# Adaptive-norm layer with retention heads, RWKV heads and an output projection

A Trainium2 kernel in Tile, and a series of changes to it. Each change is traced through the code, then its result is given.

The kernel streams weight blocks through `raw`, `hi` and `lo` tiles, and TensorE multiplies each split block as three products, mostly into PSUM accumulators of tag `acc`. `go` walks the list of blocks and, between groups of three matmuls, `tick` steps Python generators that trace the RWKV chunk recurrence, the retention heads, the modulation and the output steps. A cost model held in `clk` decides in which order generator steps enter the code, and `flag`, `wait` and `drain` order them where one generator needs another. Short-lived PSUM results use the three `tp` banks, the recurrence uses the two `ch` banks, and SBUF work tiles share slots by tag. Semaphores between engines and the release of slots follow from each tile's recorded reads and writes.

## The inputs

The reference program's inputs, by name, type and shape:

~~~text
x_prompt: float32 [1, 256, 2048]
x_sample: float32 [8, 4, 2048]
c_prompt: float32 [1, 2048]
c_sample: float32 [8, 2048]
state_ret: float32 [1, 8, 8, 256, 256]
state_rwkv: float32 [1, 8, 32, 64, 64]
state_shift: float32 [1, 8, 2048]
norm_w: float32 [1, 2048]
w_ada: float32 [1, 2048, 6144]
b_ada: float32 [1, 6144]
w_in: float32 [1, 2048, 16576]
mu_shift: float32 [1, 6336]
w0_decay: float32 [1, 2048]
w2_decay: float32 [1, 96, 2048]
a0: float32 [1, 2048]
a2: float32 [1, 96, 2048]
k_k: float32 [1, 2048]
k_a: float32 [1, 2048]
r_k: float32 [1, 32, 64]
ln_x_w: float32 [1, 2048]
ln_x_b: float32 [1, 2048]
w_out: float32 [1, 4096, 2048]
final_norm_w: float32 [2048]
~~~

## The kernel

This version passes the check below. Parts that the changes do not touch are left out, as marked.

~~~python
import math
from contextlib import ExitStack
import numpy as np
import concourse.bass as bass
import concourse.tile as tile
from concourse import mybir
from concourse._compat import with_exitstack
F32 = mybir.dt.float32
F32R = mybir.dt.float32r
AF = mybir.ActivationFunctionType
ALU = mybir.AluOpType
AX = mybir.AxisListType
PSUM = bass.MemoryType.PSUM
P = 128
D = 2048
KT = D // P
TP = 256
NB = 8
TS = 4
NS = NB * TS
NR = TP + NS
C_PREV = 0
C_PR = NB
C_SM = NB + TP
NH = NB + NR
RH = 8
WH = 32
LORA = 96
C_SHIFT = (8192, 10240, 12288)
C_RWG = 14336
C_LORA = 16384
CH = 32
HB = CH // 2
NC = TP // CH
LAMBDA = math.exp(-0.5)
def _consts():
# ... lines 37 to 45 left out
    pos = np.concatenate([np.arange(TP), np.tile(2048 + np.arange(TS), NB)]).astype(np.float32)
# ... lines 47 to 85 left out
CONSTS, CW = _consts()
CFIRST = CW["cos"][0]
GAM = [1.0 - 2.0 ** (-5.0 - h) for h in range(RH)]
# ... lines 89 to 96 left out
):
# ... lines 98 to 100 left out
    MUL, ADD, SUB = ALU.mult, ALU.add, ALU.subtract
    ctx.enter_context(tc.manual_schedule())
    cp = ctx.enter_context(tc.tile_pool(name="cp", bufs=1))
    wp = ctx.enter_context(tc.tile_pool(name="wp", bufs=1))
    pacc = ctx.enter_context(tc.tile_pool(name="pacc", bufs=3, space=PSUM))
    ptp = ctx.enter_context(tc.tile_pool(name="ptp", bufs=3, space=PSUM))
    pch = ctx.enter_context(tc.tile_pool(name="pch", bufs=2, space=PSUM))
    yp = ctx.enter_context(tc.tile_pool(name="yp", bufs=1))
    mx = ctx.enter_context(tc.tile_pool(name="mx", bufs=1))
    rw_ctx = ctx.enter_context(ExitStack())
    rwp = rw_ctx.enter_context(tc.tile_pool(name="rw", bufs=1))
    hp_ctx = ctx.enter_context(ExitStack())
    hp_ = hp_ctx.enter_context(tc.tile_pool(name="hp", bufs=1, side="right"))
    def tps(name):
        return ptp.tile([P, 512], F32, tag="tp", name=name)
    def mm(out, lhsT, rhs, start=True, stop=True):
        T.matmul(out, lhsT, rhs, start=start, stop=stop)
    def tt(eng, out, in0, in1, op):
        eng.tensor_tensor(out=out, in0=in0, in1=in1, op=op)
    def stt(out, in0, scalar, in1, op0, op1):
        V.scalar_tensor_tensor(out=out, in0=in0, scalar=scalar, in1=in1, op0=op0, op1=op1)
# ... lines 122 to 126 left out
    def act(out, in_, func, scale=1.0, bias=0.0):
        S.activation(out=out, in_=in_, func=func, bias=bias, scale=scale)
# ... lines 129 to 134 left out
    cst0 = cp.tile([P, CFIRST], F32, name="cst0")
    cst1 = cp.tile([P, CONSTS.shape[1] - CFIRST], F32, name="cst1")
    def K(name):
        o, n = CW[name]
        return cst0[:, o:o + n] if o < CFIRST else cst1[:, o - CFIRST:o - CFIRST + n]
    idn = K("ident")
    y = yp.tile([P, 32, NR], F32, name="y")
    yf = y.rearrange("p a b -> p (a b)")
    pt1 = cp.tile([P, P], F32, name="pt1")
    pt2 = cp.tile([P, 96], F32, name="pt2")
    der = cp.tile([P, 48 + 64], F32, name="der")
    modG = cp.tile([P, KT, 9], F32, name="modG")
    modS = rwp.tile([P, 32, 9], F32, tag="on", name="modS")
    cT = cp.tile([P, 9 * KT + 32], F32, name="cT")
    nhalf = cp.tile([P, 18], F32, name="nhalf")
    mul = cp.tile([LORA, 4], F32, name="mul")
    twd = cp.tile([LORA, NR], F32, name="twd")
    tad = cp.tile([LORA, NR], F32, name="tad")
    HS = rwp.tile([P, KT, 9], F32, tag="itmp", name="HS")
    Hhi = hp_.tile([P, KT, NH], F32R, name="Hhi")
    Hlo = hp_.tile([P, KT, NH], F32R, name="Hlo")
    class Ctx:
        def __init__(self):
            self.done, self.urgent, self.dep = {}, False, 0.0
        def ready(self):
            return max(self.done.values(), default=0.0)
    clk = {"PE": 0.0, "DVE": 0.0, "ACT": 0.0, "POOL": 0.0, "DMA": 0.0}
    cur = [Ctx()]
    LAT = 0.2
    SAME = 0.12
# ... lines 165 to 171 left out
    def free(ap):
        n = 1
        for d in ap.shape[1:]:
            n *= d
        return n
# ... lines 177 to 194 left out
    def c_act(name, a, k):
        return (free(k["out"] if "out" in k else a[0]) * 0.94 + 100) * 1e-3
    def c_pool(name, a, k):
        n = free(k["out"] if "out" in k else a[0])
        if k.get("op") == ALU.pow:
            pow_end[0] = max(clk["POOL"], cur[0].ready()) + n * 0.182
        return (n * (182 if k.get("op", k.get("op0")) == ALU.pow else 2.2) + 70) * 1e-3
    class Eng:
        def __init__(self, name, e, cost):
            self.name, self.e, self.cost = name, e, cost
        def __getattr__(self, n):
            f = getattr(self.e, n)
            def g(*a, **k):
                account(self.name, self.cost(n, a, k))
                return f(*a, **k)
            return g
    V, S = Eng("DVE", nc.vector, c_dve), Eng("ACT", nc.scalar, c_act)
    G, T = Eng("POOL", nc.gpsimd, c_pool), Eng("PE", nc.tensor, c_pe)
    active, flags = [], {}
    pow_end = [0.0]
    IY = 1
    SP = 99
    SPC = 1.2
    BM = 0.8
    PM = 1.5
    def pool_free():
        return max(clk["POOL"], pow_end[0] + PM)
    LIM = {"DVE": 2, "ACT": 2}
    EARLY = 0.4
    SOON = 1.5
    def spawn(gen, delay=0):
        active.append([gen, Ctx(), clk["PE"] + 0.7 * delay, None, None])
    THR = 0
    WIN = 3.4
    recent = []
    def load_of_pe():
        since = clk["PE"] - WIN
        while recent and recent[0][0] < since:
            recent.pop(0)
        return sum(c for _, c in recent) / WIN
    PART, CHAIN = "part", "chain"
    HOLD = 0.8
    def tick(all_=False, parted=False):
        held = []
        for item in sorted(active, key=lambda i: not i[1].urgent):
            now = clk["PE"]
            if not all_ and load_of_pe() < THR:
                break
            if max(item[1].ready(), item[2]) > now + EARLY:
                continue
            if not item[1].urgent and any(clk[e] > now + LIM[e] for e in LIM):
                continue
            if item[3] is not None:
                if item[4] is None:
                    item[4] = now
                held.append(item)
            else:
                step(item)
        if all_ or parted or len(held) > 1 or any(item[3] == CHAIN or clk["PE"] - item[4] >= HOLD for item in held):
            for item in held:
                step(item)
    def step(item):
        old, cur[0] = cur[0], item[1]
        item[4] = None
        try:
            item[3] = next(item[0])
        except StopIteration:
            active.remove(item)
        cur[0] = old
    def flag(name):
        flags[name] = cur[0].ready()
    def wait(*names):
        while not all(n in flags for n in names):
            yield
        cur[0].done["flag"] = max(flags[n] for n in names)
        yield
    def pace(us=0.7):
        cur[0].done["DMA"] = clk["PE"] + us
        yield
    def dma(us):
        clk["DMA"] = max(clk["DMA"], clk["PE"]) + us
        return clk["DMA"] + 2.2
    def drain(*names):
        n0 = 0
        while not all(n in flags for n in names):
            tick(True)
            clk["PE"] += 0.2
            n0 += 1
            assert n0 < 20000, (names, [(i[0].__name__, i[0].gi_frame.f_lineno) for i in active], sorted(map(str, flags)))
    RAW, SPL, AHEAD, GR = 6, 4, 3, 3
    blocks = []
    PB = 0.3
    VC = 1.0
    HOL = 0
    SLK = 1
    ADA_TAGS = ("b4", "vkt", "s0b", "s0b", "AR", "BKt", "SC", "BK", "UV", "XR")
    class Block:
        def __init__(self, src, slots, after=None, before=None, is_split=True, width=512):
            self.src, self.slots, self.after = src, slots, ({} if after is None else after)
            self.before, self.is_split, self.width = before, is_split, width
            self.raw = self.hi = self.lo = None
            self.step, self.free, self.ticks, self.tag, self.at = 0, 1e9, 1, None, (0, 2)
        def load(self):
            if self.tag is None:
                self.raw = wp.tile([P, 512], F32, tag="raw", name="raw", bufs=RAW)
            else:
                self.raw = mx.tile([P, 1024], F32, tag=self.tag, name="raw", bufs=ADA_TAGS.count(self.tag))
# ... lines 302 to 305 left out
        def prep(self, step, slack=False):
            self.step = step + 1
            if not self.is_split:
                return
            a = slice(0, self.width)
            old, cur[0] = cur[0], Ctx()
            if step == 0:
                self.hi = wp.tile([P, 512], F32R, tag="hi", name="whi", bufs=SPL)
                S.copy(self.hi[:, a], self.raw[:, a])
            else:
                self.lo = wp.tile([P, 512], F32R, tag="lo", name="wlo", bufs=SPL)
                pool = clk["DVE"] > clk["PE"] + VC and pool_free() < clk["PE"] + PB
                tt(G if pool else V, self.lo[:, a], self.raw[:, a], self.hi[:, a].bitcast(F32), SUB)
                self.free = cur[0].ready()
            cur[0] = old
    def wblocks(src, ncol, kgroups, widths, rhs, n, evacs, before=None, spare=None, kc=2, merge=True):
        accs = [None] * len(widths)
        out = []
        last = len(kgroups) - 1
        for ki, k0 in enumerate(kgroups):
            slots, after = [], {}
            blk = Block(src[k0 * P:(k0 + kc) * P], slots, after, before if ki == 0 else None, width=kc * ncol)
            mine = [[(blk, k0 + k2, j, k2, kind) for k2 in range(kc) for kind in (0, 1)] +
                    [(blk, k0 + k2, j, k2, 2) for k2 in range(kc)] for j in range(len(widths))]
            if len(widths) == 1:
                seq, blk.at = mine[0], (0, 2)
            elif ki == 0 and merge:
                held, seq, blk.at = mine[1], mine[0], (0, 1)
            elif ki == 1 and merge:
                seq, blk.at = mine[0] + held + mine[1], (4, 5)
            else:
                seq, blk.at = mine[0] + mine[1], (0, 2)
            def slot(part, ki=ki):
                for b, k, j, k2, kind in part:
                    w, o = widths[j], sum(widths[:j])
                    first = k == kgroups[0] and kind == 0
                    if first:
                        pool, tag = {"ch": (pch, "ch"), "tp": (ptp, "tp")}.get(spare[j] if spare else "", (pacc, "acc"))
                        accs[j] = pool.tile([P, 512], F32, tag=tag, name="acc2" if spare else "acc")
                    a = slice(k2 * ncol + o, k2 * ncol + o + w)
                    rh, rl = rhs(k)
                    mm(accs[j][:w, :n], (b.lo if kind == 2 else b.hi)[:, a], rl if kind == 1 else rh,
                       start=first, stop=(ki == last and k2 == kc - 1 and kind == 2))
            for i in range(0, len(seq), GR):
                slots.append(lambda part=seq[i:i + GR], slot=slot: slot(part))
            if ki == last:
                for j in range(len(widths)):
                    after[(3 * kc // GR) * (j + 1) - 1] = (lambda j=j: evacs(j, accs[j]))
            out.append(blk)
        return out
    loaded = [0]
    ring = {}
    def feed(n):
        while loaded[0] < n:
            b = blocks[loaded[0]]
            q, lim = ring.setdefault(b.tag, []), RAW if b.tag is None else ADA_TAGS.count(b.tag)
            if len(q) >= lim and q[-lim].free > clk["PE"] + HOL:
                break
            q.append(b)
            b.load()
            loaded[0] += 1
    def go(final=False):
        i = go.pos
        n = len(blocks)
        while i < n:
            if not final and i + 16 > n:
                break
            feed(n)
            b = blocks[i]
            while b.step < 2:
                b.prep(b.step)
            clk["PE"] = max(clk["PE"], b.there)
            if b.before:
                b.before()
            m = len(b.slots)
            for s in range(m):
                b.slots[s]()
                if s in b.after:
                    old, cur[0] = cur[0], Ctx()
                    cur[0].done["PE"] = clk["PE"] + LAT
                    b.after[s]()
                    cur[0] = old
                t, left = i + 1, AHEAD
                while t < n and (not blocks[t].is_split or blocks[t].step == 2):
                    left -= blocks[t].is_split
                    t += 1
                if (t < n and blocks[t].raw is not None and (left > 1 or left == 1 and s in b.at) and
                        blocks[t].there < clk["PE"] + SOON):
                    blocks[t].prep(blocks[t].step, left <= SLK)
                if s == m - 1:
                    b.free = min(b.free, clk["PE"] + LAT)
                feed(n)
                for _ in range(b.ticks):
                    tick(parted=not b.is_split)
            i += 1
        go.pos = i
    go.pos = 0
    ada_done, ada_tag = [], [0]
    def ada_blocks(n):
        out, box = [], {}
        per = 4 if n < 16 else 2
        nb = KT // per
        for kb in range(nb):
            blk = Block(w_ada[0, kb * per * P:(kb + 1) * per * P, n * 256:(n + 1) * 256], [], {}, None, False,
                        per * 256)
            if n < 16:
                blk.tag = ADA_TAGS[ada_tag[0] % len(ADA_TAGS)]
                ada_tag[0] += 1
            def slot(kb=kb, blk=blk):
                k0 = per * kb
                if k0 == 0 or per == 2 and kb % 2 == 0:
                    box["ps"] = tps("adaps")
                ps = box["ps"]
                for k in range(k0, k0 + per):
                    mm(ps[32 * (k % 4):32 * (k % 4) + 32, 0:256], cT[:, 9 * k:9 * k + 32],
                       blk.raw[:, (k - k0) * 256:(k - k0 + 1) * 256],
                       start=(k < 4 or per == 2), stop=(k >= KT - 4 or per == 2))
                old, cur[0] = cur[0], Ctx()
                cur[0].done["PE"] = clk["PE"] + LAT
                if kb == (1 if per == 2 else nb - 1):
                    if ada_done:
                        drain(ada_done[-1])
                    ada_done.append(("ada", n))
                    box["sb"] = mx.tile([P, 256], F32, tag="adasb", name="adasb")
                    S.copy(box["sb"], ps[:, 0:256])
                elif per == 2 and kb % 2 == 1:
                    tt(V, box["sb"], ps[:, 0:256], box["sb"], ADD)
                if kb == nb - 1:
                    spawn(fin(cur[0].ready()))
                cur[0] = old
            blk.slots.append(slot)
            blk.ticks = (kb % 2) if per == 2 else 4 if kb == nb - 1 else 0
            out.append(blk)
        def fin(t):
            cur[0].done["sb"] = t
            yield
            ps2 = tps("adat")
            for f in range(2):
                mm(ps2[:, 16 * f:16 * f + 9], box["sb"][:, f * P:(f + 1) * P], K("selada"))
            src = ps2[:, 0:32].rearrange("p (f i) -> p f i", f=2)[:, :, 0:9]
            bia = pt1[:, 2 * n:2 * n + 2].unsqueeze(2).to_broadcast([P, 2, 9])
            dst = modS[:, 2 * n:2 * n + 2, :] if n < 16 else modG[:, 2 * n - 32:2 * n - 30, :]
            if n // 8 == 1:
                stt(dst, src, 1.0, bia, ADD, ADD)
                nw = pt1[:, 48 + 2 * (n - 8):50 + 2 * (n - 8)].unsqueeze(2).to_broadcast([P, 2, 9])
                tt(V, dst, dst, nw, MUL)
            else:
                tt(V, dst, src, bia, ADD)
            flag(("ada", n))
        return out
    c9h = [mx.tile([9, 1024], F32, tag=t, name="c9") for t in ("AR", "BKt")]
# ... lines 457 to 463 left out
    pr1 = mx.tile([P, P], F32, tag="kf", name="pr1")
    pr2 = mx.tile([96, P], F32, tag="khi", name="pr2")
# ... lines 466 to 485 left out
    for i in range(2):
        th = mx.tile([9, 1024], F32, tag="SC", name="th")
# ... lines 488 to 498 left out
    st = cp.tile([P, 4], F32, name="st")
    st2 = cp.tile([P, 4], F32, name="st2")
    G.memset(st, 1.0)
    G.memset(st2, 1.0)
    for i, a in enumerate((xt[0], xt[1], xs)):
        n = a.shape[0]
        for hh, acc in enumerate((st, st2)):
            junk = mx.tile([P, 1024], F32, tag="BK" if hh else "UV", name="junk")
# ... lines 507 to 519 left out
    def hnorm(k):
# ... lines 521 to 526 left out
        hf = rwp.tile([P, NH], F32, tag="wc", name="hf", bufs=2)
# ... lines 528 to 547 left out
    def w_tile(name, tag="wc"):
        return rwp.tile([P, NH], F32, tag=tag, name=name, bufs=2)[:, 0:NR]
# ... lines 550 to 556 left out
    KG = tuple(range(0, KT, 2))
    def in_group(c0, shift, evacs, before=None, ncol=256, widths=(P, P), spare=None, merge=True):
        return wblocks(w_in[0, :, c0:c0 + ncol], ncol, KG, widths, shift_rhs if shift else plain_rhs,
                       NH if shift else NR, evacs, before, spare, merge=merge)
    def lora_evac(j, acc):
        dst = (twd, tad)[j]
# ... lines 563 to 568 left out
    for i in range(2):
        ep = rwp.tile([P, NC, 33], F32, name=f"ep{i}")
        es = rwp.tile([P, NB, 5], F32, name=f"es{i}")
        V.memset(ep[:, :, 0:1], 1.0)
        V.memset(es[:, :, 0:1], 1.0)
        eps_.append((ep, es))
    keep = rwp.tile([P, NR], F32, name="keep")
    V.memset(keep, 1.0)
    V.memset(keep[:, 0:TP:CH], 0.0)
    V.memset(keep[:, TP:NR:TS], 0.0)
    def shift_gen():
        for g in range(4):
            ps = tps("shp")
            for i in range(4):
                T.transpose(ps[0:9, i * P:(i + 1) * P], HS[:, 4 * g + i, :], idn)
            so = mx.tile([9, 512], F32, tag="b4", name="sho")
            S.copy(so, ps[0:9, :])
            yield
            store(out=shift_p[0, :, g * 512:(g + 1) * 512], in_=so[0:1, :])
            store(out=shift_s[0, :, g * 512:(g + 1) * 512], in_=so[1:9, :])
            yield
    def rwkv_blocks(q):
        f0 = 256 * q
        PT = [2 * q, 2 * q + 1]
        B = {"q": q}
# ... lines 594 to 599 left out
        def before():
            if q > 0:
                drain(("bk", q - 1))
            B["w2"] = w2 = rwp.tile([LORA, 2, 256], F32, tag="w2", name="w2")
            load(out=w2[:, 0, :], in_=w2_decay[0, :, f0:f0 + 256])
            load(out=w2[:, 1, :], in_=a2[0, :, f0:f0 + 256])
            B["w2t"] = clk["PE"] + 6.0
            B["em"] = rwp.tile([P, 2, NR], F32, tag="em", name="em")
            B["ta"] = rwp.tile([P, 2, NR], F32, tag="ta", name="ta")
            B["dec"] = [rwp.tile([P, 16], F32, tag=f"dec{p}", name="dec", bufs=2) for p in range(2)]
            spawn(lora_gen(), 4)
            spawn(main_gen())
        def load_state():
            spawn(state_gen())
        def state_gen():
# ... lines 615 to 617 left out
            for p in range(2):
                s0r = rwp.tile([P, NB, 2, 32], F32, tag=f"s0r{p}", name="s0r")
# ... lines 620 to 631 left out
        def evac(what):
            def f(j, acc):
                if what == "g":
                    silu2(sg[:, j, :], acc[:, :NR])
                else:
                    i = "rkv".index(what)
                    if what != "r" and j == 0:
                        if q > 0:
                            drain(("bps", q - 1))
                        B[what + "w"] = rwp.tile([P, 2, NR], F32, tag=what + "w", name=what + "w")
# ... lines 642 to 679 left out
        def main_gen():
# ... lines 681 to 700 left out
            AR = mx.tile([P, 2, 9, 2, CH], F32, tag="AR", name="AR")
# ... lines 702 to 715 left out
            for p in range(2):
                ep, es = eps_[p]
                tt(V, AR[:, p, 0:8, 1, :], c9(r[:, p, 0:TP]), ep[:, :, 1:33], MUL)
                tt(V, bb(AR[:, p, 8, 1, :]), bb(r[:, p, TP:NR]), es[:, :, 1:5], MUL)
                yield
            BK = mx.tile([P, 2, 9, 2, CH], F32, tag="BK", name="BK")
            for p in range(2):
                stt(BK[:, p, :, 0, :], c9(ta[:, p]), 0.5, c9(em[:, p]), MUL, MUL)
                tt(V, BK[:, p, :, 1, :], c9(kps[p]), c9(em[:, p]), MUL)
                yield
                stt(kps[p], r[:, p], rkc(p), kps[p], MUL, MUL)
            flag(("bk", q))
            BKt = mx.tile([P, 2, 9, 64], F32, tag="BKt", name="BKt")
            SC = mx.tile([P, 2, 9, 64], F32, tag="SC", name="SC")
            UV = mx.tile([P, 2, 9, 64], F32, tag="UV", name="UV")
            B.update(AR=AR, BKt=BKt, SC=SC, UV=UV)
            mk = K("mwkv")
            flat = lambda t: t.rearrange("p a t -> p (a t)")
            for p in range(2):
                yield PART
                for c0, c1, m0 in ((0, 8, 0), (8, 9, 64)):
                    scp = tps("scp")
                    for c in range(c0, c1):
                        for h in hs2:
                            mm(scp[h, 64 * (c - c0):64 * (c - c0) + 64], flat(BK[h, p, c]), flat(AR[h, p, c]))
                    n = c1 - c0
                    tt(V, SC[:, p, c0:c1, :], scp[:, 0:64 * n].rearrange("p (c t) -> p c t", t=64),
                       mk[:, m0:m0 + 64].unsqueeze(1).to_broadcast([P, n, 64]), MUL)
                yield from pace(SPC)
            B["zt"] = mx.tile([P, 1056], F32, tag="b4", name="zt")
            spawn(inv_gen(), 1)
            spawn(turn_gen(BK, BKt))
            yield from wait(("v", q))
            spawn(bonus_gen(kps))
            vw = B["vw"]
            for p in range(2):
                V.transpose(UV[:, p, :, 32:64], c9(vw[:, p, :]))
                yield
                for h in range(2):
                    S.copy(UV[quad(h, 1), p, :, 0:32], UV[quad(h, 0), p, :, 32:64])
                yield
            if q > 0:
                yield from wait(("xr", q - 1))
            XR = mx.tile([P, 2, 9, 64], F32, tag="XR", name="XR")
            B["XR"] = XR
            for p in range(2):
                yield PART
                for c0, c1 in ((0, 8), (8, 9)):
                    avp = tps("avp")
                    for c in range(c0, c1):
                        for h in hs2:
                            v = slice(h.start + 32, h.stop)
                            mm(avp[h, 64 * (c - c0):64 * (c - c0) + 64], SC[v, p, c, :], UV[v, p, c, :])
                    act(XR[:, p, c0:c1, :].rearrange("p c k -> p (c k)"), avp[:, 0:64 * (c1 - c0)], AF.Copy,
                        scale=K("amask"))
                yield from pace(SPC)
            yield from wait(("inv", q), ("bkt", q))
            B["s0"] = mx.tile([P, 2, NB, 64], F32, tag="b4", name="s0")
            B["xs"] = rwp.tile([P, 2, 64], F32, tag="MR", name="xs")
            for p in range(2):
                spawn(sample_gen(p), 2 + p)
            yield from chain_gen()
            yield from wait(("smp", q, 0), ("smp", q, 1), ("bps", q))
            yield from out_gen()
        def head_sum(src, dst, norm=False):
            hsum = rwp.tile([P, 2, 9], F32, tag="hsum", name="hsum")
            hsh = rwp.tile([P, 2, 9], F32, tag="hsh", name="hsh")
            for p in range(2):
                tq = rwp.tile([P, NR], F32, tag="tq", name="tq")
# ... lines 785 to 796 left out
        def bonus_gen(kps):
# ... lines 798 to 802 left out
            flag(("bps", q))
        def turn_gen(BK, BKt):
            for a in range(2):
                V.transpose(BKt[:, :, :, 32 * a:32 * a + 32], BK[:, :, :, a, :])
                yield
            for h in range(2):
                low, high = BKt[quad(h, 0), :, :, 32:64], BKt[quad(h, 1), :, :, 0:32]
                sw = B["zt"][96:128, 0:576].rearrange("t (p c k) -> t p c k", p=2, c=9)
                S.copy(sw, low)
                S.copy(low, high)
                S.copy(high, sw)
                yield
            flag(("bkt", q))
        def inv_gen():
            SC = B["SC"]
            cur[0].urgent = False
            zt = B["zt"]
            z = zt[0:32, 0:1024].rearrange("s (t b) -> s t b", b=32)
            xt_ = zt[64:96, 0:1024].rearrange("s (t b) -> s t b", b=32)
            xr_ = zt[0:32, 0:512].rearrange("t (s b) -> t s b", b=32)
            xbf = zt[32:64, 0:1024]
            x3 = xbf.rearrange("b (t s) -> b t s", s=CH)
            diag = zt[32:64].rearrange("b (a r) -> b a r", a=2)[:, :, 0:512].rearrange(
                "b a (t s) -> b a t s", s=CH)[:, :, :, 0:HB]
            itmp = rwp.tile([P, 256], F32, tag="itmp", name="itmp")
            for h in range(2):
                for p in range(2):
                    o = (2 * h + p) * 8
                    S.copy(z[:, :, o:o + 8].rearrange("s t c -> s c t"), SC[64 * h:64 * h + 32, p, 0:8, 0:CH])
            yield
            V.transpose(xbf, z.rearrange("s t b -> s (t b)"))
            V.memset(xbf[:, ::33], 1.0)
            G.memset(x3[:, HB:, 0:HB], 0.0)
            yield
            cur[0].dep = SAME
            for j in range(1, HB - 1):
                n = HB - 1 - j
                shape = [32, 2, n, j]
                tv = itmp[32:64, :2 * n * j].rearrange("b (a i s) -> b a i s", a=2, s=j)
                tt(V, tv, diag[:, :, j + 1:, j:j + 1].to_broadcast(shape), diag[:, :, j:j + 1, 0:j].to_broadcast(shape), MUL)
                tt(V, diag[:, :, j + 1:, 0:j], diag[:, :, j + 1:, 0:j], tv, ADD)
                if j % IY == 0:
                    yield
            cur[0].dep = 0.0
            V.transpose(xr_.rearrange("t s b -> t (s b)"), x3[:, :, 0:HB].rearrange("b t s -> b s t"))
            V.transpose(xt_.rearrange("s t b -> s (t b)"), xbf)
            B["WT"] = WT = rwp.tile([P, 2, NC, CH], F32, tag="WT", name="WT")
            MR = rwp.tile([P, 2 * NC, HB], F32, tag="MR", name="MR")
            wv = WT.rearrange("s p c t -> s (p c) t")
            yield
            for h in range(2):
                S.copy(MR[ha2[h]], xr_[:, :, 16 * h:16 * h + 16].rearrange("t s b -> t b s"))
            for h in range(2):
                S.copy(wv[ha2[h]], xt_[:, :, 16 * h:16 * h + 16].rearrange("s t b -> s b t"))
            yield PART
            ps = tps("iva")
            for i in range(2 * NC):
                for a in ha2:
                    mm(ps[a, HB * i:HB * i + HB], SC[a, i // NC, i % NC, 0:CH], MR[a, i, :])
            S.copy(itmp[0:32], ps[0:32, 0:256])
            V.tensor_copy(itmp[64:96], ps[64:96, 0:256])
            yield PART
            ps = tps("ivb")
            for i in range(2 * NC):
                for a in ha2:
                    mm(ps[a.start:a.start + HB, HB * i:HB * i + HB], itmp[a, HB * i:HB * i + HB], wv[a, i, HB:])
            for a in ha2:
                a = slice(a.start, a.start + HB)
                V.tensor_copy(wv[a, :, HB:], ps[a, 0:256].rearrange("s (i t) -> s i t", t=HB))
            yield
            flag(("inv", q))
        def chain_gen():
            AR, BKt, UV, XR, WT, dec = B["AR"], B["BKt"], B["UV"], B["XR"], B["WT"], B["dec"]
            St, SP = [None, None], [None, None]
            cur[0].urgent = False
            chs = [pch.tile([P, 512], F32, tag="ch", name="ch") for p in range(2)]
            yield PART
            for c in range(NC):
                if c > 0:
                    for p in range(2):
                        for h in hs2:
                            mm(chs[p][h, 0:64], AR[h, p, c].rearrange("p a t -> p (a t)"), St[p][h, :])
                        tt(V, XR[:, p, c, :], chs[p][:, 0:64], XR[:, p, c, :], ADD)
                    yield CHAIN
                for p in range(2):
                    for a in ha2:
                        mm(chs[p][a, 64:128], WT[a, p, c, :], XR[a, p, c, :])
                    S.copy(UV[0:32, p, c, :], chs[p][0:32, 64:128])
                    V.tensor_copy(UV[64:96, p, c, :], chs[p][64:96, 64:128])
                yield CHAIN
                for p in range(2):
                    for h in hs2:
                        mm(chs[p][h, 128:192], BKt[h, p, c, :], UV[h, p, c, :])
                    sn = rwp.tile([P, 64], F32, tag=f"S{p}", name=f"S{p}", bufs=2)
                    d = dec[p][:, c:c + 1]
                    if c == 0:
                        ts(V, sn, chs[p][:, 128:192], d, None, MUL)
                    else:
                        stt(sn, chs[p][:, 128:192], d, SP[p], MUL, ADD)
                    St[p] = sn
                    if c < NC - 1:
                        sp = rwp.tile([P, 64], F32, tag=f"SP{p}", name=f"SP{p}")
                        ts(V, sp, sn, dec[p][:, c + 1:c + 2], None, MUL)
                        SP[p] = sp
                yield CHAIN
            sos = []
            for p in range(2):
                so = rwp.tile([P, 64], F32, tag=f"SP{p}", name="so")
                V.transpose(so, St[p])
                sos.append(so)
            spawn(so_gen(sos), 3)
            cur[0].urgent = False
        def so_gen(sos):
            for p in range(2):
                for h in range(2):
                    for kh in range(2):
# ... lines 919 to 922 left out
                        yield from pace()
        def state_out(p, s0r):
            for h in range(2):
                for kh in range(2):
                    for vh in range(2):
                        store(out=rwkv_s[0, :, 2 * PT[p] + h, 32 * vh:32 * vh + 32,
                                         32 * kh:32 * kh + 32].rearrange("b v k -> v b k"),
                              in_=s0r[64 * h + 32 * kh:64 * h + 32 * kh + 32, :, vh, :])
                        dma(0.19)
                        yield from pace()
            flag(("out", q, p))
        def sample_gen(p):
            AR, BKt, SC, UV, XR, dec = B["AR"], B["BKt"], B["SC"], B["UV"], B["XR"], B["dec"]
            yield from wait(("s0r", q), ("bkt", q))
            bm = K("bmask").unsqueeze(2).to_broadcast([P, NB, 64])
            fl = lambda t: t.rearrange("p b v -> p (b v)")
            s0r = B["s0r"][p]
            s0, xs_, uvm = B["s0"][:, p], B["xs"][:, p], s0r.rearrange("p b v k -> p b (v k)")
            V.transpose(fl(s0), s0r.rearrange("p b v k -> p (b v k)"))
            yield PART
            xps = tps("xps")
            for h in hs2:
                mm(xps[h], AR[h, p, 8].rearrange("p a t -> p (a t)"), fl(s0)[h])
            tt(V, uvm, xps.rearrange("p (b v) -> p b v", b=NB), bm, MUL)
            V.tensor_reduce(out=xs_, in_=uvm.rearrange("p b v -> p v b"), axis=AX.X, op=ADD)
            tt(V, XR[:, p, 8, :], XR[:, p, 8, :], xs_, ADD)
            tt(V, s0, s0, dec[p][:, 8:16].unsqueeze(2).to_broadcast([P, NB, 64]), MUL)
            yield PART
            for it in range(3):
                ups = tps("ups")
                src = XR if it == 0 else UV
                for a in ha2:
                    mm(ups[a, 0:64], SC[a, p, 8, 0:CH], src[a, p, 8, :])
                for a in ha2:
                    tt(V, UV[a, p, 8, :], ups[a, 0:64], XR[a, p, 8, :], ADD)
                yield PART if it < 2 else None
            tt(G, uvm, UV[:, p, 8, :].unsqueeze(1).to_broadcast([P, NB, 64]), bm, MUL)
            yield PART
            sps = tps("sps")
            for h in hs2:
                mm(sps[h], BKt[h, p, 8, :], fl(uvm)[h])
            tt(V, uvm, sps.rearrange("p (b v) -> p b v", b=NB),
               dec[p][:, 8:16].unsqueeze(2).to_broadcast([P, NB, 64]), MUL)
            yield
            tt(V, fl(s0), fl(s0), fl(uvm), ADD)
            yield
            V.transpose(s0r.rearrange("p b v k -> p (b v k)"), fl(s0))
            yield
            spawn(state_out(p, s0r))
            flag(("smp", q, p))
        def out_gen():
            SC, UV, XR = B["SC"], B["UV"], B["XR"]
            bst = rwp.tile([P, 18, 6], F32, tag="bst", name="bst")
            gst = rwp.tile([P, 3, 18], F32, tag="gst", name="gst")
            for p in range(2):
                yield PART
                for c0, c1 in ((0, 8), (8, 9)):
                    ops = tps("ops")
                    for c in range(c0, c1):
                        for h in hs2:
                            mm(ops[h, 64 * (c - c0):64 * (c - c0) + 64], SC[h, p, c, :], UV[h, p, c, :])
                    xv = XR[:, p, c0:c1, :].rearrange("p c k -> p (c k)")
                    tt(V, xv, ops[:, 0:64 * (c1 - c0)], xv, ADD)
                yield from pace(SPC)
            flag(("ops", q))
            for p in range(2):
                for c in range(9):
                    V.bn_stats(bst[:, 9 * p + c], XR[:, p, c, :])
                yield
            mean, dif, var = gst[:, 0], gst[:, 1], gst[:, 2]
            tt(V, mean, bst[:, :, 1], bst[:, :, 4], ADD)
            tt(V, dif, bst[:, :, 1], bst[:, :, 4], SUB)
            tt(V, var, bst[:, :, 2], bst[:, :, 5], ADD)
            tt(V, dif, dif, dif, MUL)
            stt(var, dif, 16.0, var, MUL, ADD)
            ts(V, mean, mean, 0.5, None, MUL)
            yield
            ts(G, var, var, 1.0 / 64, 64e-5, MUL, ADD)
            tt(G, var, var, nhalf[:, 0:18], ALU.pow)
            yield
            for p in range(2):
                tt(V, XR[:, p], XR[:, p], gst[:, 0, 9 * p:9 * p + 9].unsqueeze(2).to_broadcast([P, 9, 64]), SUB)
                yield
            for p in range(2):
                o = XR[:, p]
                tt(V, o, o, gst[:, 2, 9 * p:9 * p + 9].unsqueeze(2).to_broadcast([P, 9, 64]), MUL)
                on = rwp.tile([P, NR], F32, tag="on", name="on")
                yield
                for h in range(2):
                    S.copy(o[quad(h, 0), :, 32:64], o[quad(h, 1), :, 0:32])
                yield
                V.transpose(c9(on), o[:, :, 32:64])
                yield
                if p == 1:
                    flag(("xr", q))
                stt(on, on, lnw(p), yd(p), MUL, ADD)
                stt(yd(p), on, lnb(p), sg[:, p], ADD, MUL)
                yield
            flag(("rw", q))
# ... lines 1022 to 1026 left out
    def rtile(shape, tag, bufs=1, dt=F32):
        return mx.tile(shape, dt, tag=tag, name=tag, bufs=bufs)
# ... lines 1029 to 1032 left out
    def ret_blocks(h):
        f0 = 256 * h
        B = {}
# ... lines 1036 to 1059 left out
        def gev(j, acc):
# ... lines 1061 to 1064 left out
            if j == 1:
                flag(("rg", h))
        def before():
            spawn(mix())
        def after_prev(what):
            if h > 0:
                drain((what, h - 1))
        def mix():
# ... lines 1073 to 1096 left out
            def rep(t, dt):
                return t[:, dt, TP:NR].rearrange("p (b t) -> p b t", t=4).unsqueeze(2).to_broadcast([P, NB, 4, 4])
# ... lines 1099 to 1152 left out
            def norm2(i):
                act(on[i], on[i], AF.Identity, scale=rs[:, i, 0:1], bias=rs[:, i, 1:2])
# ... lines 1155 to 1193 left out
            for r in range(2):
                while 2 * r + 1 not in there:
                    yield
                cur[0].done["DMA"] = max(there[2 * r], there[2 * r + 1])
                yield PART
                cps = tps("rcr")
                for dt in range(2):
# ... lines 1201 to 1209 left out
                for x in range(2):
                    s0 = S0[2 * r + x]
                    ups = [tps("ups") for gi in range(2)]
                    for dt in range(2):
                        for gi in range(2):
                            mm(ups[gi][:, 256 * dt:256 * dt + 256], k4[gs[2 * x + gi], dt * P:(dt + 1) * P],
                               v4[gs[2 * x + gi], r])
                    for gi in range(2):
                        stt(s0[:, gi], s0[:, gi], GAM[h] ** TS, ups[gi].rearrange("p (d e) -> p d e", d=2), MUL, ADD)
                    yield PART if x == 0 else None
                    for gi in range(2):
                        store(out=ret_s[0, 4 * x + 2 * gi + r, h].rearrange("(dt d) e -> d dt e", d=P), in_=s0[:, gi])
                    t = dma(1.46)
                    if r == 0:
                        spawn(next_s0(2 + x, t))
                    if r == 1 and x == 0:
                        yield from norm1(2)
# ... lines 1227 to 1241 left out
            flag(("ret", h))
        return (in_group(f0, False, rot(0), before) + in_group(2048 + f0, False, rot(1)) +
                in_group(4096 + f0, False, vev) + in_group(6144 + f0, False, gev))
    lora = in_group(C_LORA, True, lora_evac, ncol=2 * LORA, widths=(LORA, LORA), spare=("ch", "ch"), merge=False)
    first = rwkv_blocks(0)
    for g in range(8):
# ... lines 1248 to 1259 left out
    NT = 24
# ... lines 1261 to 1269 left out
    O = {}
# ... lines 1271 to 1278 left out
    def first_split():
        yield from wait(("bkt", 7))
        pair = mx.tile([P, 2, 2, NR], F32R, tag="BK", name="ypair")
# ... lines 1282 to 1284 left out
    CUT = 24
# ... lines 1286 to 1294 left out
    def out_pool(first, n):
        p2 = ctx.enter_context(tc.tile_pool(name=f"p2{first}", bufs=1, side="right" if first == 1 else "left",
                                            reuse_waits="tile"))
        for i in range(first, first + n):
            O[i] = tuple(p2.tile([P, 2, NR], F32R, name=f"y{part}{i}") for part in ("hi", "lo"))
# ... lines 1300 to 1321 left out
    sst = mx.tile([P, 3, KT], F32, tag="adasb", name="sst")
    G.memset(sst, 0.0)
    def out_evac(o0):
        def f(j, acc):
            o = o0 + j
            drain(("ada", 16 + o // 2))
            yt = mx.tile([P, NR], F32, tag=f"rot{o % 2}", name="yt")
            act(yt[:, 0:TP], acc[:, 0:TP], AF.Copy, scale=modG[:, o, 0:1])
            tt(V, bb(yt[:, TP:NR]), bb(acc[:, TP:NR]),
               modG[:, o, 1:9].unsqueeze(2).to_broadcast([P, NB, TS]), MUL)
            spawn(out_gen2(o, yt), 3)
        return f
    def out_gen2(o, yt):
# ... lines 1335 to 1340 left out
        jk = mx.tile([P, 3, P], F32, tag="vT" if o % 2 else "sgr", name="jk")
# ... lines 1342 to 1349 left out
        flag(("o", o))
    place = {k0 + d: (i, d) for i, k0 in enumerate(korder) for d in range(2)}
    y_rhs = lambda k: tuple(part[:, place[k][1], :] for part in O[place[k][0]])
    def out_group(o0, n, kg, kc, before=None):
        return wblocks(w_out[0, :, o0 * P:(o0 + n) * P], n * P, kg, (P,) * n, y_rhs, NR, out_evac(o0), before, kc=kc)
    ob = out_group(0, 2, korder, 2, out_before)
    for b, k0 in zip(ob, korder):
        old = b.before
        b.before = (lambda old=old, k0=k0: (old() if old else None, drain(("ys", k0))))
    kfour = korder[::2]
    oc = out_group(2, 1, kfour, 4)
    late = [b for n in range(NT, 24) for b in ada_blocks(n)]
    per = 2
    for b in [x for i in range(7) for x in (ob[2 * i], ob[2 * i + 1], oc[i])] + ob[14:] + oc[7:]:
        blocks.extend([b] + late[:per])
        del late[:per]
    blocks.extend(late)
    blocks.extend(out_group(3, 1, kfour, 4))
    for o0 in range(4, KT, 2):
        blocks.extend(out_group(o0, 2, korder, 2))
    go(final=True)
    drain(*[("o", o) for o in range(KT)])
    rr = mx.tile([P, 3], F32, name="rr")
# ... lines 1373 to 1384 left out
_INS = ['x_prompt', 'x_sample', 'c_prompt', 'c_sample', 'state_ret', 'state_rwkv', 'state_shift',
        'norm_w', 'w_ada', 'b_ada', 'w_in', 'mu_shift', 'w0_decay', 'w2_decay', 'a0', 'a2', 'k_k',
        'k_a', 'r_k', 'ln_x_w', 'ln_x_b', 'w_out', 'final_norm_w']
_OUTS = [((1, 256, 2048), 'float32'), ((8, 4, 2048), 'float32'), ((1, 1, 8, 256, 256), 'float32'),
         ((1, 1, 32, 64, 64), 'float32'), ((1, 1, 2048), 'float32'), ((1, 8, 8, 256, 256), 'float32'),
         ((1, 8, 32, 64, 64), 'float32'), ((1, 8, 2048), 'float32')]
def kernel(**inputs):
# ... lines 1392 to 1396 left out
    for name, a in named:
        arrays[f"in_{name}_dram"] = a
        args.append(nc.dram_tensor(f"in_{name}_dram", a.shape, mybir.dt.from_np(a.dtype), kind="ExternalInput").ap())
    for i, (shape, dtype) in enumerate(_OUTS):
        dt = mybir.dt.from_np(np.dtype(dtype))
        args.append(nc.dram_tensor(f"out_{i}_dram", shape, dt, kind="ExternalOutput").ap())
# ... lines 1403 to 1407 left out
~~~

## The check

Each version is built for the chip and then run in the instruction-level simulator with its race detector on. The run must end, and the outputs must be finite and agree with the reference within bounds. A version can fail by a data race (a PSUM bank conflict among them), a semaphore race, a deadlock, NaN or inf, wrong values, a read of memory that it has not written, or a refusal by the build. The simulator fills memory that was never written with NaN and refuses most reads of bytes that still belong to an earlier tile. Tile gives a tile its slot at its first write; tiles of one tag take their slots in the order in which the code first writes them, while other ready work may be reordered; a deadlock over slots is found when the kernel is built.

## Change 1, to the kernel above

~~~diff
--- before.py
+++ after.py
@@ -861,7 +861,7 @@
                     mm(ps[a, HB * i:HB * i + HB], SC[a, i // NC, i % NC, 0:CH], MR[a, i, :])
             S.copy(itmp[0:32], ps[0:32, 0:256])
             V.tensor_copy(itmp[64:96], ps[64:96, 0:256])
-            yield PART
+            yield
             ps = tps("ivb")
             for i in range(2 * NC):
                 for a in ha2:
@@ -876,20 +876,19 @@
             St, SP = [None, None], [None, None]
             cur[0].urgent = False
             chs = [pch.tile([P, 512], F32, tag="ch", name="ch") for p in range(2)]
-            yield PART
             for c in range(NC):
                 if c > 0:
                     for p in range(2):
                         for h in hs2:
                             mm(chs[p][h, 0:64], AR[h, p, c].rearrange("p a t -> p (a t)"), St[p][h, :])
                         tt(V, XR[:, p, c, :], chs[p][:, 0:64], XR[:, p, c, :], ADD)
-                    yield CHAIN
+                    yield
                 for p in range(2):
                     for a in ha2:
                         mm(chs[p][a, 64:128], WT[a, p, c, :], XR[a, p, c, :])
                     S.copy(UV[0:32, p, c, :], chs[p][0:32, 64:128])
                     V.tensor_copy(UV[64:96, p, c, :], chs[p][64:96, 64:128])
-                yield CHAIN
+                yield
                 for p in range(2):
                     for h in hs2:
                         mm(chs[p][h, 128:192], BKt[h, p, c, :], UV[h, p, c, :])
~~~

The change turns the hold before the `ivb` matmuls and two `CHAIN` holds in `chain_gen` into plain yields, and drops the yield before its loop. Two things are to be checked: whether the `chs` tiles take both `ch` slots without waiting on work that depends on the chain, and whether the `ivb` matmuls read `itmp` only after both copies from `iva` have written it.

`pch` has `bufs=2`. The printed users of tag `ch` are the `lora` group's two accumulators, whose `evacs` are called by `go` itself, and the two `chs` tiles of each `q`. For `q > 0`, `main_gen` passes `wait(("xr", q - 1))` before it makes `XR`, and `out_gen` sets that flag only after the earlier `chain_gen` has returned. Every read of the earlier pair, down to `sn` at `c = 7`, is therefore already in the code. `wait(("inv", q), ("bkt", q))` still stands before the first matmul, so dropping the yield only brings the same writes one step forward. Both slots come free through work traced earlier.

`S.copy(itmp[0:32], ...)` and `V.tensor_copy(itmp[64:96], ...)` stand above the changed yield, and the sixteen iterations of `ivb` matmuls stand below it in the same generator. Both writes are recorded on `itmp`, so TensorE waits for ScalarE and for VectorE. A plain yield lets other steps in between but removes neither dependency, and `itmp` keeps its single slot until these matmuls, its last readers.

Verdict: it passes the check.

Result: the version passed the check.

## Change 2, to the kernel above

~~~diff
--- before.py
+++ after.py
@@ -244,23 +244,12 @@
                 continue
             if not item[1].urgent and any(clk[e] > now + LIM[e] for e in LIM):
                 continue
-            if item[3] is not None:
-                if item[4] is None:
-                    item[4] = now
-                held.append(item)
-            else:
-                step(item)
-        if all_ or parted or len(held) > 1 or any(item[3] == CHAIN or clk["PE"] - item[4] >= HOLD for item in held):
-            for item in held:
-                step(item)
-    def step(item):
-        old, cur[0] = cur[0], item[1]
-        item[4] = None
-        try:
-            item[3] = next(item[0])
-        except StopIteration:
-            active.remove(item)
-        cur[0] = old
+            old, cur[0] = cur[0], item[1]
+            try:
+                next(item[0])
+            except StopIteration:
+                active.remove(item)
+            cur[0] = old
     def flag(name):
         flags[name] = cur[0].ready()
     def wait(*names):
@@ -396,7 +385,7 @@
                     b.free = min(b.free, clk["PE"] + LAT)
                 feed(n)
                 for _ in range(b.ticks):
-                    tick(parted=not b.is_split)
+                    tick()
             i += 1
         go.pos = i
     go.pos = 0
@@ -1216,7 +1205,7 @@
                                v4[gs[2 * x + gi], r])
                     for gi in range(2):
                         stt(s0[:, gi], s0[:, gi], GAM[h] ** TS, ups[gi].rearrange("p (d e) -> p d e", d=2), MUL, ADD)
-                    yield PART if x == 0 else None
+                    yield
                     for gi in range(2):
                         store(out=ret_s[0, 4 * x + 2 * gi + r, h].rearrange("(dt d) e -> d dt e", d=P), in_=s0[:, gi])
                     t = dma(1.46)
@@ -1358,9 +1347,10 @@
         b.before = (lambda old=old, k0=k0: (old() if old else None, drain(("ys", k0))))
     kfour = korder[::2]
     oc = out_group(2, 1, kfour, 4)
+    nl = 1
     late = [b for n in range(NT, 24) for b in ada_blocks(n)]
     per = 2
-    for b in [x for i in range(7) for x in (ob[2 * i], ob[2 * i + 1], oc[i])] + ob[14:] + oc[7:]:
+    for b in ob[:16 - nl] + oc[:7] + ob[16 - nl:] + oc[7:]:
         blocks.extend([b] + late[:per])
         del late[:per]
     blocks.extend(late)
~~~

The change removes the holding of marked generator steps from `tick`, and puts most `oc` blocks after the first fifteen `ob` blocks. Two things are to be checked: whether every `tps` bank is released without waiting on a later `tp` tile under the new step order, and whether each `oc` block reads its `O` tiles only after the matching `("ys", k0)` has been drained.

`ptp` has three banks. One `next` runs a generator from yield to yield without interruption, and the printed steps read a bank before they yield: `scp`, `xps`, `sps` and `ops` by VectorE, `avp` by ScalarE. The changed retention step takes two `ups` banks, and both `stt` calls stand before its `yield`. An `adaps` bank can stay open across `drain(ada_done[-1])`; with the `ups` pair that makes three, the number of slots. Stepping without holds permutes whole write-and-read steps of the generators, so at most three `tp` banks are open at once.

`b.before` of each `ob` block drains its own `("ys", k0)`, and `go` calls it before that block's slots. In the version it starts from, `oc[i]` for `i < 7` followed `ob[0]` to `ob[2 * i + 1]`, fourteen blocks at most. Now it follows `ob[0]` to `ob[14]`, and `oc[7]` still follows all sixteen. `y_rhs` is evaluated inside the slot, and `prep` touches only `raw`, `hi` and `lo`, so each read of `O` comes after those drains. Two `ob` accumulators and one `oc` accumulator fill the three `acc` banks.

Verdict: it passes the check.

Result: the version passed the check.

## Change 3, to the kernel above

~~~diff
--- before.py
+++ after.py
@@ -233,7 +233,7 @@
             recent.pop(0)
         return sum(c for _, c in recent) / WIN
     PART, CHAIN = "part", "chain"
-    HOLD = 0.8
+    HOLD = 2.5
     def tick(all_=False, parted=False):
         held = []
         for item in sorted(active, key=lambda i: not i[1].urgent):
@@ -281,13 +281,13 @@
             clk["PE"] += 0.2
             n0 += 1
             assert n0 < 20000, (names, [(i[0].__name__, i[0].gi_frame.f_lineno) for i in active], sorted(map(str, flags)))
-    RAW, SPL, AHEAD, GR = 6, 4, 3, 3
+    RAW, SPL, AHEAD, GR = 5, 4, 3, 3
     blocks = []
     PB = 0.3
     VC = 1.0
     HOL = 0
     SLK = 1
-    ADA_TAGS = ("b4", "vkt", "s0b", "s0b", "AR", "BKt", "SC", "BK", "UV", "XR")
+    ADA_TAGS = ("b4", "b4", "vkt", "s0b", "s0b", "AR", "BKt", "SC", "BK", "UV", "XR")
     class Block:
         def __init__(self, src, slots, after=None, before=None, is_split=True, width=512):
             self.src, self.slots, self.after = src, slots, ({} if after is None else after)
@@ -313,7 +313,7 @@
                 self.hi = wp.tile([P, 512], F32R, tag="hi", name="whi", bufs=SPL)
                 S.copy(self.hi[:, a], self.raw[:, a])
             else:
-                self.lo = wp.tile([P, 512], F32R, tag="lo", name="wlo", bufs=SPL)
+                self.lo = wp.tile([P, 512], F32R, tag="lo", name="wlo", bufs=SPL - 1)
                 pool = clk["DVE"] > clk["PE"] + VC and pool_free() < clk["PE"] + PB
                 tt(G if pool else V, self.lo[:, a], self.raw[:, a], self.hi[:, a].bitcast(F32), SUB)
                 self.free = cur[0].ready()
@@ -581,7 +581,7 @@
             ps = tps("shp")
             for i in range(4):
                 T.transpose(ps[0:9, i * P:(i + 1) * P], HS[:, 4 * g + i, :], idn)
-            so = mx.tile([9, 512], F32, tag="b4", name="sho")
+            so = mx.tile([9, 512], F32, tag="b4", name="sho", bufs=2)
             S.copy(so, ps[0:9, :])
             yield
             store(out=shift_p[0, :, g * 512:(g + 1) * 512], in_=so[0:1, :])
@@ -742,7 +742,7 @@
                     tt(V, SC[:, p, c0:c1, :], scp[:, 0:64 * n].rearrange("p (c t) -> p c t", t=64),
                        mk[:, m0:m0 + 64].unsqueeze(1).to_broadcast([P, n, 64]), MUL)
                 yield from pace(SPC)
-            B["zt"] = mx.tile([P, 1056], F32, tag="b4", name="zt")
+            B["zt"] = mx.tile([P, 1056], F32, tag="b4", name="zt", bufs=2)
             spawn(inv_gen(), 1)
             spawn(turn_gen(BK, BKt))
             yield from wait(("v", q))
@@ -769,11 +769,9 @@
                     act(XR[:, p, c0:c1, :].rearrange("p c k -> p (c k)"), avp[:, 0:64 * (c1 - c0)], AF.Copy,
                         scale=K("amask"))
                 yield from pace(SPC)
+            for p in range(2):
+                spawn(sample_gen(p), p)
             yield from wait(("inv", q), ("bkt", q))
-            B["s0"] = mx.tile([P, 2, NB, 64], F32, tag="b4", name="s0")
-            B["xs"] = rwp.tile([P, 2, 64], F32, tag="MR", name="xs")
-            for p in range(2):
-                spawn(sample_gen(p), 2 + p)
             yield from chain_gen()
             yield from wait(("smp", q, 0), ("smp", q, 1), ("bps", q))
             yield from out_gen()
@@ -937,13 +935,15 @@
             bm = K("bmask").unsqueeze(2).to_broadcast([P, NB, 64])
             fl = lambda t: t.rearrange("p b v -> p (b v)")
             s0r = B["s0r"][p]
-            s0, xs_, uvm = B["s0"][:, p], B["xs"][:, p], s0r.rearrange("p b v k -> p b (v k)")
+            s0u = mx.tile([P, 2, NB, 64], F32, tag="b4", name="s0u", bufs=2)
+            s0, uvm = s0u[:, 0], s0u[:, 1]
             V.transpose(fl(s0), s0r.rearrange("p b v k -> p (b v k)"))
             yield PART
             xps = tps("xps")
             for h in hs2:
                 mm(xps[h], AR[h, p, 8].rearrange("p a t -> p (a t)"), fl(s0)[h])
             tt(V, uvm, xps.rearrange("p (b v) -> p b v", b=NB), bm, MUL)
+            xs_ = rwp.tile([P, 64], F32, tag="bst", name="xs")
             V.tensor_reduce(out=xs_, in_=uvm.rearrange("p b v -> p v b"), axis=AX.X, op=ADD)
             tt(V, XR[:, p, 8, :], XR[:, p, 8, :], xs_, ADD)
             tt(V, s0, s0, dec[p][:, 8:16].unsqueeze(2).to_broadcast([P, NB, 64]), MUL)
@@ -1358,9 +1358,10 @@
         b.before = (lambda old=old, k0=k0: (old() if old else None, drain(("ys", k0))))
     kfour = korder[::2]
     oc = out_group(2, 1, kfour, 4)
+    nl = 1
     late = [b for n in range(NT, 24) for b in ada_blocks(n)]
     per = 2
-    for b in [x for i in range(7) for x in (ob[2 * i], ob[2 * i + 1], oc[i])] + ob[14:] + oc[7:]:
+    for b in ob[:16 - nl] + oc[:7] + ob[16 - nl:] + oc[7:]:
         blocks.extend([b] + late[:per])
         del late[:per]
     blocks.extend(late)
~~~

The change raises `HOLD`, re-sizes `raw`, `lo` and `b4`, spawns `sample_gen` before the `inv` wait with its own `s0u`, and reorders `oc` blocks. Two things are to be checked: whether `zt` and both `s0u` tiles can pass through two `b4` slots without a cyclic wait, and whether three `lo` slots suffice for blocks prepared `AHEAD` of the matmuls that release them.

`zt` takes one of two `b4` slots, and each of the two samples makes an `s0u` in the same tag. `sample_gen` is spawned above the `("inv", q)` wait and waits only for `("s0r", q)` and `("bkt", q)`. Besides its waits for `("v", q)` and, for `q > 0`, `("xr", q - 1)`, `main_gen` yields eight times before these spawns; `inv_gen` yields seventeen times, fourteen in its `j` loop, before its last reads of `zt`.

Sample 0's `V.transpose` takes the second slot, then the generator rests at `yield PART`, up to `HOLD = 2.5`. Sample 1's `V.transpose` needs a third slot. The Trainium skill's page "PSUM — Partial Sum Buffer" states that VectorE's queue is strict FIFO. `zt` is freed only after `inv_gen`'s remaining VectorE work, and sample 0's `s0u` only after `tt(V, uvm, xps` and what follows. Both stand behind the waiting transpose, so the circle closes.

Three `lo` slots face block `i` and up to three prepared blocks. The fourth waits for block `i`'s last `kind == 2` matmuls, whose operands are already written; that wait is separate from `b4`, where VectorE stops.

Verdict: it deadlocks.

Result: the version deadlocked.

~~~text
DeadlockException: Deadlock detected!
Tile s0u_2479 (needed by I-2480, InstStreamTranspose from kernel.py::209) is waiting for a slot of tag 'b4' of pool 'mx' (bufs=2); all of that tag's slots are held by s0u_2477, zt_2106.
Tile wlo_2528 (needed by I-2529, InstTensorTensor from kernel.py::209) is waiting for a slot of tag 'lo' of pool 'wp' (bufs=3); all of that tag's slots are held by wlo_2424, wlo_2470, wlo_2496.
Tile raw_2583 (needed by I-2584, InstDMACopy from kernel.py::303) is waiting for a slot of tag 'raw' (without tag= or offset=, a tile's tag is its name) of pool 'wp' (bufs=5); all of that tag's slots are held by raw_2402, raw_2417, raw_2453, raw_2489, raw_2530.
[cut]
~~~

## Change 4, to the kernel above

~~~diff
--- before.py
+++ after.py
@@ -281,13 +281,13 @@
             clk["PE"] += 0.2
             n0 += 1
             assert n0 < 20000, (names, [(i[0].__name__, i[0].gi_frame.f_lineno) for i in active], sorted(map(str, flags)))
-    RAW, SPL, AHEAD, GR = 6, 4, 3, 3
+    RAW, SPL, AHEAD, GR = 5, 4, 3, 3
     blocks = []
     PB = 0.3
     VC = 1.0
     HOL = 0
     SLK = 1
-    ADA_TAGS = ("b4", "vkt", "s0b", "s0b", "AR", "BKt", "SC", "BK", "UV", "XR")
+    ADA_TAGS = ("b4", "b4", "vkt", "s0b", "s0b", "AR", "BKt", "SC", "BK", "UV", "XR")
     class Block:
         def __init__(self, src, slots, after=None, before=None, is_split=True, width=512):
             self.src, self.slots, self.after = src, slots, ({} if after is None else after)
@@ -313,7 +313,7 @@
                 self.hi = wp.tile([P, 512], F32R, tag="hi", name="whi", bufs=SPL)
                 S.copy(self.hi[:, a], self.raw[:, a])
             else:
-                self.lo = wp.tile([P, 512], F32R, tag="lo", name="wlo", bufs=SPL)
+                self.lo = wp.tile([P, 512], F32R, tag="lo", name="wlo", bufs=SPL - 1)
                 pool = clk["DVE"] > clk["PE"] + VC and pool_free() < clk["PE"] + PB
                 tt(G if pool else V, self.lo[:, a], self.raw[:, a], self.hi[:, a].bitcast(F32), SUB)
                 self.free = cur[0].ready()
@@ -581,7 +581,7 @@
             ps = tps("shp")
             for i in range(4):
                 T.transpose(ps[0:9, i * P:(i + 1) * P], HS[:, 4 * g + i, :], idn)
-            so = mx.tile([9, 512], F32, tag="b4", name="sho")
+            so = mx.tile([9, 512], F32, tag="b4", name="sho", bufs=2)
             S.copy(so, ps[0:9, :])
             yield
             store(out=shift_p[0, :, g * 512:(g + 1) * 512], in_=so[0:1, :])
@@ -742,7 +742,7 @@
                     tt(V, SC[:, p, c0:c1, :], scp[:, 0:64 * n].rearrange("p (c t) -> p c t", t=64),
                        mk[:, m0:m0 + 64].unsqueeze(1).to_broadcast([P, n, 64]), MUL)
                 yield from pace(SPC)
-            B["zt"] = mx.tile([P, 1056], F32, tag="b4", name="zt")
+            B["zt"] = mx.tile([P, 1056], F32, tag="b4", name="zt", bufs=2)
             spawn(inv_gen(), 1)
             spawn(turn_gen(BK, BKt))
             yield from wait(("v", q))
@@ -769,11 +769,9 @@
                     act(XR[:, p, c0:c1, :].rearrange("p c k -> p (c k)"), avp[:, 0:64 * (c1 - c0)], AF.Copy,
                         scale=K("amask"))
                 yield from pace(SPC)
+            for p in range(2):
+                spawn(sample_gen(p), p)
             yield from wait(("inv", q), ("bkt", q))
-            B["s0"] = mx.tile([P, 2, NB, 64], F32, tag="b4", name="s0")
-            B["xs"] = rwp.tile([P, 2, 64], F32, tag="MR", name="xs")
-            for p in range(2):
-                spawn(sample_gen(p), 2 + p)
             yield from chain_gen()
             yield from wait(("smp", q, 0), ("smp", q, 1), ("bps", q))
             yield from out_gen()
@@ -937,13 +935,15 @@
             bm = K("bmask").unsqueeze(2).to_broadcast([P, NB, 64])
             fl = lambda t: t.rearrange("p b v -> p (b v)")
             s0r = B["s0r"][p]
-            s0, xs_, uvm = B["s0"][:, p], B["xs"][:, p], s0r.rearrange("p b v k -> p b (v k)")
+            s0u = mx.tile([P, 2, NB, 64], F32, tag="b4", name="s0u", bufs=2)
+            s0, uvm = s0u[:, 0], s0u[:, 1]
             V.transpose(fl(s0), s0r.rearrange("p b v k -> p (b v k)"))
             yield PART
             xps = tps("xps")
             for h in hs2:
                 mm(xps[h], AR[h, p, 8].rearrange("p a t -> p (a t)"), fl(s0)[h])
             tt(V, uvm, xps.rearrange("p (b v) -> p b v", b=NB), bm, MUL)
+            xs_ = rwp.tile([P, 64], F32, tag="bst", name="xs")
             V.tensor_reduce(out=xs_, in_=uvm.rearrange("p b v -> p v b"), axis=AX.X, op=ADD)
             tt(V, XR[:, p, 8, :], XR[:, p, 8, :], xs_, ADD)
             tt(V, s0, s0, dec[p][:, 8:16].unsqueeze(2).to_broadcast([P, NB, 64]), MUL)
@@ -1358,9 +1358,10 @@
         b.before = (lambda old=old, k0=k0: (old() if old else None, drain(("ys", k0))))
     kfour = korder[::2]
     oc = out_group(2, 1, kfour, 4)
+    nl = 1
     late = [b for n in range(NT, 24) for b in ada_blocks(n)]
     per = 2
-    for b in [x for i in range(7) for x in (ob[2 * i], ob[2 * i + 1], oc[i])] + ob[14:] + oc[7:]:
+    for b in ob[:16 - nl] + oc[:7] + ob[16 - nl:] + oc[7:]:
         blocks.extend([b] + late[:per])
         del late[:per]
     blocks.extend(late)
~~~

The change shrinks `raw` and `lo`, gives `b4` two slots, spawns `sample_gen` before the `inv` wait with per-`p` `s0u` and `xs` tiles, and reorders `oc` blocks. Two things are to be checked: whether a `lo` tile prepared three blocks ahead gets its slot without blocking the matmuls that free it, and whether the second `s0u` gets a `b4` slot without blocking `inv_gen`'s use of `zt`.

With `AHEAD` at 3, `go` prepares the third block ahead at `b.at`, which is `(0, 2)` for an ordinary two-column block of four slots. Its `lo` write is traced after slot 2, while blocks `i` to `i + 2` hold the three `lo` slots. It waits for the last two `kind == 2` matmuls of block `i`, in slot 3. Those read a `lo` tile written earlier, not the waiting tile, so no operand of theirs depends on that write.

Tag `b4` has two slots, and `zt` holds one while `inv_gen` runs its fourteen `j` steps. Both samples are spawned above the `("inv", q)` wait, and their own wait names only `("s0r", q)` and `("bkt", q)`; `turn_gen` sets the latter after four yields. Sample 0's `V.transpose` into `s0u` takes the second slot and keeps it past `yield PART`.

Sample 1's `V.transpose` then waits at the front of VectorE's in-order queue. The VectorE multiplies, adds and transposes that lead to `zt`'s last reads are queued behind it, as is sample 0's closing transpose. Neither slot can be returned, so the build stops.

Verdict: it deadlocks.

Result: the version deadlocked.

~~~text
DeadlockException: Deadlock detected!
Tile s0u_2404 (needed by I-2405, InstStreamTranspose from kernel.py::209) is waiting for a slot of tag 'b4' of pool 'mx' (bufs=2); all of that tag's slots are held by s0u_2377, zt_2052.
Tile raw_2447 (needed by I-2448, InstDMACopy from kernel.py::303) is waiting for a slot of tag 'raw' (without tag= or offset=, a tile's tag is its name) of pool 'wp' (bufs=5); all of that tag's slots are held by raw_2337, raw_2339, raw_2341, raw_2393, raw_2427.
Tile whi_2500 (needed by I-2501, InstTensorCopy from kernel.py::209) is waiting for a slot of tag 'hi' of pool 'wp' (bufs=4); all of that tag's slots are held by whi_2412, whi_2422, whi_2454, whi_2480.
If the tiles on a line above must be live at the same time, raise bufs= for their tag or give some of them another tag.
[cut]
~~~
